# A change to a kernel

A Trainium2 kernel in raw Bass. Each change is traced through the code before it is run; then its result is given, and at the end why.

## The inputs

From the reference program:

~~~python
D_MODEL = 1024
BATCH = 1
SEQ = 512
DEPTH = 2
D_MIX = D_MODEL
W_CONV = D_MIX // 4
W_GLA = D_MIX // 4
W_MLA = D_MIX // 4
W_CFM = D_MIX // 4
SC_WIDTH = 3
GLA_HEADS = 4
GLA_DV = W_GLA // GLA_HEADS
GLA_DK = GLA_DV // 2
GLA_LOWRANK = 16
GLA_TAU = 16.0
GLA_CHUNK = 64
MLA_HEADS = 4
MLA_V_DIM = W_MLA // MLA_HEADS
MLA_NOPE = 64
MLA_ROPE = 32
MLA_Q_RANK = 256
MLA_KV_RANK = 128
ROPE_BASE = 10000.0
Q_BLOCK = 128
CFM_WIDTH = 31
D_FF = 2816
FFN_CONV_WIDTH = 3
DN_ALPHA = (2.0 * DEPTH) ** 0.25
DN_BETA = (8.0 * DEPTH) ** -0.25
EPS = 1e-5
SPLIT_SIZES = (
    W_CONV, W_CONV, W_CONV,
    GLA_HEADS * GLA_DK, GLA_HEADS * GLA_DK, W_GLA, W_GLA,
    GLA_LOWRANK, GLA_LOWRANK,
    MLA_Q_RANK, MLA_KV_RANK, MLA_ROPE,
    2 * W_CFM,
)
D_IN = sum(SPLIT_SIZES)
DEPTH_2 = 1
CTX_LEN = 256
GRID_W = 64
MIX_W = 2 * D_MODEL
SSD_HEADDIM = 64
SSD_W = 3 * MIX_W // 4
SSD_HEADS = SSD_W // SSD_HEADDIM
SSD_GROUPS = 4
SSD_HPG = SSD_HEADS // SSD_GROUPS
SSD_STATE = 128
def setup_inputs(seed=0):
    out = dict(first_inputs(seed))
    for name, value in second_inputs(seed + 1).items():
        if name != "x":
            out[name + "_2"] = value
    return out
def setup_inputs(seed=0):
    import zlib
    import numpy as np
    out = dict(_drawn_inputs(seed))
    spreads = {}
    factors = {'b_gla_a': 8.0,
     'g_gla_head': 6.704,
     'g_mla_q': 6.305,
     'g_mla_kv': 4.272,
     'g_cfm_ln': 5.17,
     'b_cfm_ln': 4.92,
     'g_branch': 3.417,
     'ctx_2': 7.158,
     'c_ctx_2': 8.0,
     'b_mod_2': 2.88,
     'norm1_w_2': 5.312,
     'norm2_w_2': 3.384,
     'conv_b_2': 21.996,
     'd_skip_2': 35.232,
     'ssd_norm_w_2': 6.205,
     'pool_scale_2': 2.799,
     'router_b_2': 6.975,
     'b1_2': 24.877,
     'b2_2': 64.0,
     'final_norm_w_2': 8.148}
    for name, (base, spread) in spreads.items():
        noise = np.random.default_rng([zlib.crc32(name.encode()), seed]).standard_normal(out[name].shape)
        drawn = base * np.exp(spread * noise) if base else spread * noise
        out[name] = jnp.asarray(drawn.astype(out[name].dtype))
    for name, factor in factors.items():
        out[name] = (out[name] * factor).astype(out[name].dtype)
    return out
~~~

## The kernel

This version passes the check below. Parts that the changes do not touch are left out, as marked.

~~~python
from contextlib import ExitStack
import numpy as np
import concourse.bass as bass
from concourse import mybir
P = 128
T = 512
TB = T // P
D = 1024
KD = D // P
DEPTH = 2
D_FF = 2816
KF = D_FF // P
# ... lines 13 to 15 left out
NOPE = 64
ROPE = 32
MIX = 256
# ... lines 19 to 23 left out
GRID_W = 64
GRID_ROWS = T // GRID_W
POOL_WINDOWS = (2, 4, 8, 16)
POOL_PAD = max(POOL_WINDOWS) // 2
# ... lines 28 to 32 left out
SSD_HEADS = GROUPS * HPG
HEAD_W = 64
SSD_W = SSD_HEADS * HEAD_W
GW = HPG * HEAD_W
XC = SSD_W // P
# ... lines 38 to 41 left out
SPLITS = 6
# ... lines 43 to 54 left out
RING = 8
TILE = 1024
TWO_PI = 2.0 * np.pi
WORK = 26016
# ... lines 59 to 74 left out
def offsets(spec, start=0):
    out, at = {}, start
# ... lines 77 to 93 left out
class Count:
    def __init__(self, key, found, prefix=()):
        self.key, self.found, self.prefix, self.n = key, found, prefix, 0
    def note(self, *name):
        self.found[self.prefix + name] = (self.key, self.n)
    def up(self, *names):
        self.n += 1
        for name in names:
            self.note(*name)
        return 1
# ... lines 104 to 107 left out
def build(nc, io, marks, found):
    with ExitStack() as ctx:
        def sb(name, shape, dt=F32):
# ... lines 111 to 113 left out
        pe_done, act_done, dve_done = sem("pe_done"), sem("act_done"), sem("dve_done")
# ... lines 115 to 118 left out
        s_bias = sem("expert_biases_loaded")
# ... lines 120 to 134 left out
        s_res = sem("residual_moved")
        s_used = sem("weight_tile_used")
        s_tile = [sem(f"weight_slot{r}_loaded") for r in range(RING)]
        bank_pairs = [ctx.enter_context(nc.psum_tensor(f"bank{i}", [P, 1024], F32)) for i in range(4)]
        banks = [bank_pairs[i // 2][:, i % 2 * 512:(i % 2 + 1) * 512] for i in range(8)]
# ... lines 140 to 144 left out
        ring = sb("ring", [P, RING, TILE])
        hT = sb("hT", [P, KD, T])
        x_at = -(-nc.sbuf_base // 32) * 32
        xT = sb("xT", [P, KD, T])
        sq = sb("sq", [P, KD, T])
        rows_sb = sb("rows", [P, NROWS])
        csil = sb("csil", [P, 16])
        modv = sb("modv", [P, 48, 2])
        gains = sb("gains", [P, 3, KD])
# ... lines 154 to 160 stand in the diff
        def const(name):
            a, n = CONST_AT[name]
            return consts[:, a:a + n]
        def col(l, name, i=0):
            a = COMMON_AT[name][0] if l is None else at_ + l * LAYER_N + LAYER_AT[name][0]
            return cols[:, a + i:a + i + 1]
        def col2(name, i=0, n=1):
            a = BLOCK2_AT[name][0] + i
            return cols[:, a:a + n]
# ... lines 170 to 173 left out
        def region(n):
            place[0] += n
            assert place[0] <= WORK, place
            return work[:, place[0] - n:place[0]]
# ... lines 178 to 217 left out
        split_parts += [nc.alloc_sbuf_tensor_at(f"split_part{2 + i}", [P, TILE], F32R,
                                                offset=x_at + 4 * (KD * T + i * TILE))[:] for i in range(4)]
# ... lines 220 to 225 left out
        y_start = place[0]
# ... lines 227 to 232 left out
        xw, xs = region(SSD_W), region(SSD_W)
# ... lines 234 to 242 left out
        b_t = sq[:, 0:GROUPS, :]
        c_t = sq[:, GROUPS:2 * GROUPS, :]
        hc = work[:, seg_at:seg_at + KD * CTX].rearrange("p (k t) -> p k t", t=CTX)
        conv_x = xw[:, 0:2 * T].rearrange("p (r t) -> p r t", t=T)
        conv_c = xs[:, 0:2 * CTX].rearrange("p (r t) -> p r t", t=CTX)
        pad_x = padc[:].rearrange("p a t -> p (a t)")[:, 0:2 * (T + 4)].rearrange("p (r t) -> p r t", t=T + 4)
# ... lines 249 to 255 stand in the diff
        pooled = work[:, xw_at + 2 * T:xw_at + 6 * T].rearrange("p (r t) -> p r t", t=T)
        pool_raw = [a[:].rearrange("p a t -> p (a t)")[:, i * T:(i + 1) * T] for a in (padc, pads) for i in range(2)]
        def squares(width):
            if width == T:
                return sq[:]
            return hT[:, 0:KD * width // T, :].rearrange("p k t -> p (k t)").rearrange("p (k t) -> p k t", t=width)
# ... lines 262 to 270 left out
        w_parts = [nc.alloc_sbuf_tensor_at(f"w_part{i}", [P, TILE], F32R, offset=x_at + 4 * i * TILE)[:] for i in range(8)]
        w_parts += [parts(f"w_part{8 + i}", 1, TILE)[:, 0, :] for i in range(2 * SPLITS - 8)]
        w_hi, w_lo = w_parts[0::2], w_parts[1::2]
        biases = parts("biases", 1, 3 * D)[:, 0, :]
# ... lines 275 to 282 left out
        biases_raw = work[:, raw_at:raw_at + 3 * D]
# ... lines 284 to 308 left out
        def when(*name):
            return marks[name][1] if marks is not None else 1
        def reached(*name):
            return (sems[marks[name][0]], marks[name][1]) if marks is not None else (pe_done, 1)
# ... lines 313 to 321 left out
        def bank_of(*name):
            return banks[marks[("bank",) + name][1] if marks is not None else 0]
        @block.sync
        def _(sp):
# ... lines 326 to 330 left out
            sp.dma_start(pos_i[64:128, :], io["positions"].to_broadcast([64, T])).then_inc(s_pos, 16)
            sp.dma_start(rows_sb[:], io["rows"].to_broadcast([P, NROWS])).then_inc(s_pos, 16)
            n_tiles = io["wstream"].shape[0]
            for n in range(n_tiles):
                if n >= RING:
                    sp.wait_ge(s_used, n + 1 - RING)
                sp.dma_start(ring[:, n % RING, :], io["wstream"][tile_at(n)]).then_inc(s_tile[n % RING], 16)
# ... lines 338 to 342 left out
            def load(e, t, signal, count):
# ... lines 344 to 349 left out
                sp.dma_start(ring[:, t % RING, :], src).then_inc(s_tile[t % RING], 16)
# ... lines 351 to 363 left out
            last = blocks_but_last(sp)
# ... lines 365 to 367 left out
            sp.wait_ge(s_put, last * 16 + 16)
# ... lines 369 to 371 left out
            sp.dma_start(io["out"].rearrange("p (k t) -> p k t", t=T), xT[:]).then_inc(s_out, 16)
            sp.wait_ge(s_out, 16)
        @block.gpsimd
        def _(pool):
# ... lines 376 to 379 left out
            did = Count("pool", found)
# ... lines 381 to 383 left out
            pool.wait_ge(pe_done, when("full", "up", DEPTH - 1, KF - 1, 1))
            pool.dma_start(hc, io["ctx"].rearrange("p (k t) -> p k t", t=CTX)).then_inc(s_ctx, 16)
            pool.wait_ge(act_done, when("norm_out", ("ln2", DEPTH - 1), KD - 1))
            pool.dma_start(residual.rearrange("p (k t) -> p k t", t=T), hT[:]).then_inc(s_res, 16)
# ... lines 388 to 394 stand in the diff
                    pool.dma_start(biases_raw[half * 32:half * 32 + 32, at:at + n], io[name]).then_inc(s_bias, 16)
            nc.gpsimd.iota(slot_row, pattern=[[P, TB]], base=T, channel_multiplier=1,
                           allow_small_or_imprecise_dtypes=True).then_inc(pool_done, did.up())
            nc.gpsimd.iota(token_row, pattern=[[P, TB]], base=-T, channel_multiplier=1,
# ... lines 399 to 404 left out
            pool.wait_ge(pe_done, when("full", "out2", KD - 1))
# ... lines 406 to 439 left out
            pool.wait_ge(dve_done, when("biases"))
# ... lines 441 to 471 left out
            last = blocks_but_last(pool)
# ... lines 473 to 476 left out
        def _(pe):
            did = Count("pe", found)
            state = {"job": 0, "tile": 0, "pending": 0, "stream": 0, "mod": 0}
            holder = [None] * 8
            def bank(*name):
                b = state["job"] % 8
                state["job"] += 1
                if holder[b] is not None:
                    pe.wait_ge(*reached("free", *holder[b]))
                holder[b] = name
                found[("bank",) + name] = ("bank", b)
                return banks[b]
            def mm(out, l, r, start, stop, *full):
                ins = nc.tensor.matmul(out, l, r, start=start, stop=stop)
                if full:
                    ins.then_inc(pe_done, did.up(("full",) + full))
                elif state["pending"]:
                    ins.then_inc(s_used, state["pending"])
                    state["pending"] = 0
            def loaded(index):
                n = state["tile"]
                state["tile"] += 1
                found[("tile", n)] = ("tile", index)
                pe.wait_ge(s_tile[n % RING], 16 * (n // RING + 1))
                return ring[:, n % RING, :]
            def tile():
                if state["stream"] == MOD_AT:
                    state["stream"] += 6 * KD
                state["stream"] += 1
                return loaded(state["stream"] - 1)
            def modulation(c):
                out = bank("mod_rows", c)
                pe.wait_ge(act_done, when("csil"))
                first = state["tile"] % RING
# ... lines 511 to 523 left out
            def modulation_turned(c):
                pe.wait_ge(act_done, when("mod_rows_kept", c))
                out = bank("mod", c)
                for i in range(4):
                    ins = nc.tensor.transpose(out[:, i * P:(i + 1) * P], mod_rows[:, c % 2, i * P:(i + 1) * P], ident)
                ins.then_inc(pe_done, did.up(("full", "mod", c)))
            def used(n=1):
                state["pending"] += n
# ... lines 532 to 557 left out
            def running(kind, tag, src, k, ready):
                if k == 0:
                    state[kind] = bank(kind, tag)
                pe.wait_ge(*reached(*ready, k))
                mm(state[kind][:], ones_d, src[:, k, :], k == 0, k == KD - 1, *((kind, tag) if k == KD - 1 else ()))
# ... lines 563 to 579 left out
            ident, ones, ones_mix, ones_d = const("ident"), const("ones"), const("ones_mix"), const("ones_d")
            norm(("in",), xT, 0, KD, ones_d)
            for l in range(DEPTH):
# ... lines 583 to 697 left out
                first = state["stream"]
# ... lines 699 to 709 left out
                def first_pair():
                    (hi0, lo0), (hi1, lo1) = split_tile(0), split_tile(1)
                    outs = [bank("up", l, 0, v) for v in range(2)]
# ... lines 713 to 729 left out
                def up(t, c, v):
                    hi, lo = split_tile(t)
                    pe.wait_ge(dve_done, when("w_lo", l, t))
                    out = bank("up", l, c, v)
                    for k in range(KD):
                        three(out, hi, lo, h_hi, h_lo, k, k, k == 0, k == KD - 1,
                              *(("up", l, c, v) if k == KD - 1 else ()))
                    did.note("split_used", l, t)
                    used()
                def down(t, p, m):
                    hi, lo = split_tile(t)
                    pe.wait_ge(dve_done, when("w_lo", l, t))
                    out = bank("down", l, p, m)
                    for c in range(8 * p, min(8 * p + 8, KF)):
                        if m == 0:
                            pe.wait_ge(dve_done, when("act_ff", l, c))
                        last = c in (8 * p + 7, KF - 1)
# ... lines 747 to 773 left out
            def turn(c):
                for kind, n, src in (("x", TB, conv_x[:, c % 2] if c < XC else b_t[:, c - XC]),
# ... lines 776 to 778 left out
                    for b in range(n):
                        ins = nc.tensor.transpose(out[:, b * P:(b + 1) * P], src[:, b * P:(b + 1) * P], ident)
                    ins.then_inc(pe_done, did.up(("full", "tok", kind, c)))
# ... lines 782 to 802 left out
            def pool_projection(g):
                w = loaded(after_conv + z_tiles + g).rearrange("p (k m) -> p k m", m=P)
                chunks(("pool", g), lambda k: w[:, k, :], lambda k: xT[:, k, :], KD)
                used()
            def gate_projection(cg, b):
                out = bank("z", cg, b)
                for k in range(KD):
                    if b == 0 and k % 2 == 0:
                        state["z", k // 2] = loaded(after_conv + 4 * cg + k // 2).rearrange("p (k n) -> p k n", n=512)
                    mm(out[:], xT[:, k, b * P:(b + 1) * P], state["z", k // 2][:, k % 2, :], k == 0, k == KD - 1,
                       *(("z", cg, b) if k == KD - 1 else ()))
                if b == TB - 1:
                    used(4)
            pool_projection(0)
            pe.wait_ge(dve_done, when("la"))
            out = bank("cs")
            for b in range(NB):
                for d, tri in enumerate((const("upto"), const("from"))):
                    a = b * DT_W + d * SSD_HEADS
                    mm(out[:, a:a + SSD_HEADS], tri, la[:, b, d * SSD_HEADS:(d + 1) * SSD_HEADS], True, True,
# ... lines 823 to 829 stand in the diff
            for s, (d, kind, b) in enumerate(SCAN):
                if kind == "c" and s in POOL_BEFORE:
                    pool_projection(POOL_BEFORE[s])
                if kind == "x":
                    c_of = lambda g: c_t[:, g, b * P:(b + 1) * P]
                    out = bank("cb", s)
                    for g in range(GROUPS):
                        mm(out[:, g * P:(g + 1) * P], b_t[:, g, b * P:(b + 1) * P], c_of(g), True, True,
# ... lines 838 to 840 left out
                    gate_projection(*divmod(s - 2 * CB, TB))
                    def segments(g):
                        pe.wait_ge(dve_done, when("seg_in", s, g))
                        for half in range(2):
                            mm(bank("seg", s, g, half)[:, 0:GW], const(("after", "before")[d]),
# ... lines 846 to 854 left out
                    for g in range(GROUPS):
                        if g == 0:
                            pe.wait_ge(dve_done, when("state", SCAN_PREV[s]))
                        mm(bank("yoff", s, g)[:, 0:GW], c_of(g), states[:, d, g * GW:(g + 1) * GW], True, True,
# ... lines 859 to 864 left out
                pe.wait_ge(dve_done, when("xw", s))
                for g in range(GROUPS):
                    src = (btok if kind == "x" else bctx)[:, b, g * P:(g + 1) * P]
                    mm(bank("st", s, g)[:, 0:GW], src, xw[:, g * GW:(g + 1) * GW], True, True, "st", s, g)
# ... lines 869 to 903 stand in the diff
            for b in range(TB):
                mm(out[:, b * EXPERTS:(b + 1) * EXPERTS], logits_t[:, b * P:(b + 1) * P], idents, True, True,
                   *(("logits",) if b == TB - 1 else ()))
            for b in range(TB):
                for half in range(2):
                    out = bank("h2t", b, half)
                    for k in range(4):
                        ins = nc.tensor.transpose(out[:, k * P:(k + 1) * P],
                                                  xT[:, half * 4 + k, b * P:(b + 1) * P], ident)
                    ins.then_inc(pe_done, did.up(("full", "h2t", b, half)))
            pe.wait_ge(dve_done, when("chosen"))
            out = bank("rank")
            for b in range(TB + 1):
                for c in range(min(b + 1, TB)):
                    mm(out[:, b * EXPERTS:(b + 1) * EXPERTS], const("before") if c == b else ones, chosen[:, c, :],
                       c == 0, c == min(b, TB - 1), *(("rank",) if (b, c) == (TB, TB - 1) else ()))
            assert state["stream"] == io["wstream"].shape[0] - PAD_TILES
            for b in range(8):
                if holder[b] is not None:
                    pe.wait_ge(*reached("free", *holder[b]))
                    holder[b] = None
            assert state["pending"] == 0
            def meta_of_slots():
                for b in range(TB):
                    ins = nc.tensor.matmul(banks[7][:, 0:4], pick[:, b, :], picks_e[:, b, :], start=b == 0,
                                           stop=b == TB - 1)
                return ins
            def x_turned(half):
                out = banks[(6, 0)[half]]
                for k in range(4):
                    ins = nc.tensor.transpose(out[:, k * P:(k + 1) * P],
                                              block_rows[:, (half * 4 + k) * P:(half * 4 + k + 1) * P], ident)
                return ins
            def first_x_of_slots(half):
                out = banks[(6, 0)[half]]
                for k in range(4):
                    c = half * 4 + k
                    for b in range(TB):
                        ins = nc.tensor.matmul(out[:, k * P:(k + 1) * P], h2[:, b, c * P:(c + 1) * P],
                                               pick_first[:, b, :].bitcast(F32), start=b == 0, stop=b == TB - 1)
                ins.then_inc(pe_done, did.up(("first_x_t", half)))
# ... lines 945 to 948 left out
            for i in range(2):
                ins = nc.tensor.matmul(banks[5][0:1, i * P:(i + 1) * P], tab[:, i:i + 1], ident, start=True, stop=True)
            ins.then_inc(pe_done, did.up(("table_turned",)))
            first_x_of_slots(1)
            pe.wait_ge(dve_done, when("picks_e"))
            for b in range(TB):
                ins = nc.tensor.matmul(banks[7][:, 0:4], pick_first[:, b, :], picks_e_first[:, b, :], start=b == 0,
                                       stop=b == TB - 1)
            ins.then_inc(pe_done, did.up(("first_meta",)))
            pe.wait_ge(dve_done, when("table"))
            pe.wait_ge(dve_done, when("first_xg_kept"))
            pe.wait_ge(dve_done, when("biases"))
            pe.wait_ge(pool_done, when("second_pick"))
            def expert_block(i, more):
                turn_did = Count("pe", found, ("moe" if more else "moe_last",))
                def bias(out, at):
                    for n in range(2):
                        ins = nc.tensor.matmul(out[n][:], sel, biases[:, at + n * 512:at + (n + 1) * 512], start=True,
                                               stop=False)
                    return ins
                def product(t, left_hi, left_lo, out, k):
                    pe.wait_ge(s_lo, i * MOE_TILES + (t + 1))
                    hi, lo = w_hi[t % SPLITS], w_lo[t % SPLITS]
                    for p, (l, r) in enumerate(((left_hi, hi), (left_hi, lo), (left_lo, hi))):
                        for n in range(2):
                            ins = nc.tensor.matmul(out[n][:], l[:, k, :], r[:, n * 512:(n + 1) * 512], start=False,
                                                   stop=(k, p) == (KD - 1, 2))
                    ins.then_inc(s_freed, 1)
                def act_turned(half):
                    pe.wait_ge(moe_dve_done, in_turn(i, "act", half, more=more))
                    for k in range(4):
                        ins = nc.tensor.transpose(banks[6 + half][:, k * P:(k + 1) * P],
# ... lines 981 to 1014 left out
            last = blocks_but_last(pe)
# ... lines 1016 to 1035 left out
        def _(act):
            did = Count("act", found)
            norms = []
            def deviation(tag, eps="eps", width=T, scale=1.0, out=None):
# ... lines 1040 to 1047 left out
                nc.scalar.activation(out, bank_of("var", tag)[:, 0:width], ACT.Sqrt, bias=const(eps),
                    scale=scale).then_inc(act_done, did.up(("free", "var", tag), ("deviation", tag)))
# ... lines 1050 to 1351 left out
            nc.scalar.activation(flat(cs), bank_of("cs")[:, 0:NB * DT_W], ACT.Copy).then_inc(act_done,
# ... lines 1353 to 1361 left out
            for s, (d, kind, b) in enumerate(SCAN):
                if s in POOL_BEFORE:
                    pool_out(POOL_BEFORE[s])
                if kind == "x":
                    i = s - 2 * CB
                    act.wait_ge(s_res, 16)
                    act.wait_ge(pe_done, when("full", "z", *divmod(i, TB)))
                    act.wait_ge(act_done, did.n)
                    nc.scalar.activation(hT[:, i, :], bank_of("z", *divmod(i, TB))[:], ACT.Copy).then_inc(act_done,
# ... lines 1371 to 1382 left out
            for i in range(Z_BESIDE):
                act.wait_ge(act_done, did.n)
                nc.scalar.activation(hT[:, i, :], hT[:, i, :], ACT.Silu).then_inc(act_done, did.up(("z_silu", i)))
            act.wait_ge(dve_done, when("pool_pads"))
            for g in range(4):
                if g >= 2:
                    act.wait_ge(dve_done, when("pooled", g - 2))
                act.wait_ge(act_done, did.n)
                nc.scalar.activation(pool_in[:, g % 2, :, POOL_PAD:POOL_PAD + GRID_W], pool_raw[g].rearrange("p (r t) -> p r t", t=GRID_W), ACT.Copy).then_inc(act_done, did.up(("pool_kept", g)))
            def row_squares(b):
                act.wait_ge(dve_done, when("gated", Z_BESIDE + b))
                act.wait_ge(act_done, did.n)
                nc.scalar.activation(sq[:, 0:3, :].rearrange("p k t -> p (k t)"), ytok[:, b, :], ACT.Square,
                    accum_out=sumsq[:, b:b + 1]).then_inc(act_done, did.up())
            for i in range(Z_BESIDE, SSD_W // 512 * TB):
                act.wait_ge(dve_done, when("gated", i - 2) if i >= Z_BESIDE + 2 else when("scan_done"))
                act.wait_ge(pe_done, when("full", "z", *divmod(i, TB)))
                act.wait_ge(act_done, did.n)
                nc.scalar.activation(zs[:, i % 2, :], bank_of("z", *divmod(i, TB))[:], ACT.Silu).then_inc(act_done,
                    did.up(("free", "z") + divmod(i, TB), ("z_silu", i)))
                if i > Z_BESIDE:
                    row_squares(i - 1 - Z_BESIDE)
            row_squares(TB - 1)
# ... lines 1406 to 1428 stand in the diff
                if b == TB // 2:
                    act.wait_ge(dve_done, when("logits_less_max"))
                    act.wait_ge(act_done, did.n)
                    nc.scalar.activation(gate, gate, ACT.Exp).then_inc(act_done, did.up(("gate_exp",)))
                for half in range(2):
                    act.wait_ge(pe_done, when("full", "h2t", b, half))
                    act.wait_ge(act_done, did.n)
                    nc.scalar.activation(h2[:, b, half * 512:(half + 1) * 512], bank_of("h2t", b, half),
                        ACT.Copy).then_inc(act_done, did.up(("h2_row", b, half), ("free", "h2t", b, half)))
            n_tiles = io["wstream"].shape[0]
            by_slot = lambda b: banks[b].rearrange("p (k s) -> p k s", s=P)
            def round_tile(i, t):
                act.wait_ge(s_tile[t % RING], i * (16 * MOE_TILES // RING) + 16 * (n_tiles // RING + t // RING + 1))
                if t >= SPLITS:
                    act.wait_ge(s_freed, i * MOE_TILES + (t + 1 - SPLITS))
                nc.scalar.activation(w_hi[t % SPLITS], ring[:, t % RING, :], ACT.Copy).then_inc(s_hi, 1)
            act.wait_ge(pe_done, when("full", "h2t", TB - 1, 1))
            act.wait_ge(dve_done, when("normed_all", ("x2",)))
            for t in range(SPLITS):
                act.wait_ge(s_tile[t % RING], 16 * (n_tiles // RING + t // RING + 1))
                nc.scalar.activation(w_hi[t % SPLITS], ring[:, t % RING, :], ACT.Copy).then_inc(s_hi, 1)
            for half in range(2):
                act.wait_ge(pe_done, when("first_x_t", half))
                nc.scalar.activation(xg_hi[:, 4 * half:4 * half + 4, :], by_slot((6, 0)[half]),
                    ACT.Copy).then_inc(act_done, did.up(("first_xg_hi", half)))
            act.wait_ge(pe_done, when("first_meta"))
            nc.scalar.activation(meta, banks[7][:, 0:4], ACT.Copy).then_inc(act_done, did.up(("first_meta_kept",)))
            act.wait_ge(dve_done, when("table"))
            act.wait_ge(pool_done, when("first_route"))
            def expert_block(i, more):
                turn_did = Count("act", found, ("moe" if more else "moe_last",))
                def sigmoid(half):
                    act.wait_ge(moe_dve_done, in_turn(i, "g_part", half, more=more))
                    nc.scalar.activation(sig, g_part, ACT.Sigmoid, scale=SWIGLU_ALPHA).then_inc(moe_act_done,
                        turn_did.up(("sig", half)))
                def round_act(half):
                    act.wait_ge(moe_pe_done, in_turn(i, "act_t", half, more=more))
                    nc.scalar.activation(act_hi[:, 4 * half:4 * half + 4, :], by_slot(6 + half),
                        ACT.Copy).then_inc(moe_act_done, turn_did.up(("act_hi", half)))
# ... lines 1468 to 1470 left out
                if more:
                    act.wait_ge(moe_pe_done, in_turn(i, "meta", more=more))
                    nc.scalar.activation(meta, banks[7][:, 0:4], ACT.Copy).then_inc(moe_act_done,
# ... lines 1474 to 1493 left out
                for n in range(2):
                    nc.scalar.activation(y_slot[:, n * 512:(n + 1) * 512], banks[4 + n], ACT.Copy,
                        scale=gate_cur).then_inc(moe_act_done, turn_did.up(("y_kept", n)))
                if more:
                    turn_did.close()
            last = blocks_but_last(act)
# ... lines 1500 to 1508 left out
        def _(dve):
# ... lines 1510 to 1628 left out
                    nc.vector.tensor_copy(qc[0:NOPE, h, :], src[0:NOPE, :]).then_inc(dve_done, did.up(("free", "qh",
                        l, h)))
# ... lines 1631 to 1945 left out
            nc.vector.tensor_tensor(wdec[:], wdec[:], dt[:], ALU.mult).then_inc(dve_done, did.up(("free", "total")))
# ... lines 1947 to 1950 left out
            for s, (d, kind, b) in enumerate(SCAN):
# ... lines 1952 to 2028 left out
                first = s < 2
# ... lines 2030 to 2033 left out
                for g in range(GROUPS):
# ... lines 2035 to 2037 left out
                    if first:
                        dve.wait_ge(dve_done, did.n)
                        nc.vector.tensor_copy(st, src).then_inc(dve_done, did.up(("free", "st", s, g), ("state", s)))
                    else:
                        dve.wait_ge(dve_done, did.n)
                        nc.vector.tensor_tensor(st, st, src, ALU.add).then_inc(dve_done, did.up(("free", "st", s, g),
                            ("state", s)))
# ... lines 2045 to 2054 left out
            def pool_window(g):
# ... lines 2056 to 2059 left out
                lo, hi = POOL_PAD - window // 2 + 1, POOL_PAD + GRID_W + window // 2 - 1
# ... lines 2061 to 2064 left out
                while 2 * half < window:
                    lo, hi = lo + half, hi - half
                    dve.wait_ge(dve_done, did.n)
                    nc.vector.tensor_tensor(pool_s[:, 1 - cur, :, lo:hi], pool_s[:, cur, :, lo - half:hi - half],
                        pool_s[:, cur, :, lo + half:hi + half], ALU.add).then_inc(dve_done, did.up())
# ... lines 2070 to 2076 left out
                nc.vector.tensor_tensor(pooled[:, g, :].rearrange("p (r t) -> p r t", t=GRID_W), pool_s[:,
                    1 - cur, :, inner], u[:, :, inner], ALU.subtract).then_inc(dve_done, did.up(("pooled", g)))
# ... lines 2079 to 2084 left out
            gated(Z_BESIDE + 2), gated(Z_BESIDE + 3)
            dve.wait_ge(act_done, when("tok_dev"))
            nc.vector.reciprocal(rs_tok[:], rs_tok[:]).then_inc(dve_done, did.up())
            for b in range(TB):
# ... lines 2089 to 2108 stand in the diff
            nc.vector.memset(logits[:, :, EXPERTS:], NO_LOGIT).then_inc(dve_done, did.up())
            nc.vector.memset(sought[:, :, TOP_K:], NO_LOGIT).then_inc(dve_done, did.up())
            nc.vector.memset(picks[:, :, :, 3:4].bitcast(F32), 0.0).then_inc(dve_done, did.up())
            dve.wait_ge(pe_done, when("full", "router"))
# ... lines 2113 to 2120 left out
            for b in range(TB):
# ... lines 2122 to 2126 left out
                nc.vector.tensor_scalar(gate[:, b, :], logits[:, b, 0:EXPERTS], top8[:, b, 0:1], None,
                    ALU.subtract).then_inc(dve_done, did.up(("logits_less_max",)))
# ... lines 2129 to 2220 left out
            for half in range(2):
                c = slice(4 * half, 4 * half + 4)
                dve.wait_ge(act_done, when("first_xg_hi", half))
                nc.vector.tensor_tensor(xg_lo[:, c, :], by_slot((6, 0)[half]), xg_hi[:, c, :].bitcast(F32),
                    ALU.subtract).then_inc(dve_done, did.up(("first_xg_kept",)))
            for t in range(SPLITS // 2, SPLITS):
                rest_of_first_tile(t)
            def expert_block(i, more):
# ... lines 2229 to 2243 left out
                def rest_of_act(half):
                    c = slice(4 * half, 4 * half + 4)
                    dve.wait_ge(moe_act_done, in_turn(i, "act_hi", half, more=more))
                    nc.vector.tensor_tensor(act_lo[:, c, :], by_slot(6 + half), act_hi[:, c, :].bitcast(F32),
                        ALU.subtract).then_inc(moe_dve_done, turn_did.up(("act_lo", half)))
# ... lines 2249 to 2261 left out
                if more:
                    for half in range(2):
                        c = slice(4 * half, 4 * half + 4)
                        dve.wait_ge(moe_act_done, in_turn(i, "xg_hi", half, more=more))
                        nc.vector.tensor_tensor(xg_lo[:, c, :], by_slot((6, 0)[half]), xg_hi[:, c, :].bitcast(F32),
                            ALU.subtract).then_inc(moe_dve_done, turn_did.up(("xg_kept", half)))
# ... lines 2268 to 2271 left out
            last = blocks_but_last(dve)
            with dve.Fori(0, last) as i:
                expert_block(i, True)
            expert_block(last, False)
            dve.wait_ge(moe_pool_done, in_turn(last, "gate_cur", more=False))
            nc.vector.tensor_scalar(last_rows, iota, row_next, None, ALU.is_equal).then_inc(dve_done,
                did.up(("last_rows",)))
            for m in range(KD):
                dve.wait_ge(pe_done, when("full", "sums", m))
                nc.vector.scalar_tensor_tensor(out=hT[:, m, :], in0=bank_of("sums", m), scalar=modv[:, 5 * KD + m, 0:1],
# ... lines 2282 to 2287 stand in the diff
for _p in range(FFN_PARTS):
    _cs = range(8 * _p + (_p > 0), min(8 * _p + 9, KF))
    FFN_SEQ += [("up", _c, _v) for _c in _cs for _v in range(2)]
# ... lines 2291 to 2295 left out
for _l in range(DEPTH):
    MOD_AT_SPOT["var", ("ln1", _l)] = _l * (len(MOD_BEHIND) + 1)
    MOD_TURNED_AT[_l, 3] = _l * (len(MOD_BEHIND) + 1)
    for _i, _t in enumerate(MOD_BEHIND):
        MOD_AT_SPOT[_l, _t] = _l * (len(MOD_BEHIND) + 1) + 1 + _i
        MOD_TURNED_AT[_l, _t + 3] = _l * (len(MOD_BEHIND) + 1) + 1 + _i
assert DEPTH * (len(MOD_BEHIND) + 1) == MOD_CHUNKS
# ... lines 2303 to 2308 left out
PAD_TILES = 5
# ... lines 2310 to 2330 left out
    full = -(-k // 8) * 8
# ... lines 2332 to 2336 left out
def layer_tiles(inp, l):
    w = inp["w_in"][l]
    zeros = lambda n: np.zeros((D, n), w.dtype)
    cut, at = {}, 0
# ... lines 2341 to 2354 left out
    up = np.zeros((P, 512), w.dtype)
# ... lines 2356 to 2387 left out
def layout(inputs):
# ... lines 2389 to 2403 left out
    return {"x": np.ascontiguousarray(inp["x"][0].T.reshape(KD, P, T).transpose(1, 0, 2).reshape(P, KD * T)),
            "positions": inp["positions"], "cols": np.concatenate(cols, 1), "consts": constants(),
            "wstream": np.concatenate(tiles, 0), "iota": np.tile(np.arange(T, dtype=np.float32), (P, 1)),
# ... lines 2407 to 2410 left out
def kernel(**inputs):
# ... lines 2412 to 2414 left out
    def program(marks):
        nc = _bacc.Bacc("TRN2", target_bir_lowering=False, num_devices=1)
        io = {n: nc.dram_tensor(f"in_{n}", a.shape, mybir.dt.from_np(a.dtype), kind="ExternalInput").ap()
              for n, a in arrays.items()}
        io["out"] = nc.dram_tensor("out_h", (P, KD * T), F32, kind="ExternalOutput").ap()
        found = {}
# ... lines 2421 to 2426 left out
~~~

## The check

Each version is built for the chip and then run in the instruction-level simulator with its race detector on. The run must end, and the outputs must be finite and agree with the reference within bounds. A version can fail by a data race, a semaphore race, a deadlock, NaN or inf, wrong values, a read of memory that it has not written, or a refusal by the build. The simulator fills memory that was never written with NaN and refuses most reads of bytes that still belong to an earlier tile.

## Change 1, to the kernel above

~~~diff
--- before.py
+++ after.py
@@ -154,7 +154,9 @@
         rstd = sb("rstd", [P, 2, T])
         turn_tables = sb("turn_tables", [P, 2, T])
         cos_t, sin_t = turn_tables[:, 0, :], turn_tables[:, 1, :]
+        padc_at = -(-nc.sbuf_base // 32) * 32
         padc = sb("padc", [P, 2, T + CFM_TAPS - 1])
+        pads_at = -(-nc.sbuf_base // 32) * 32
         pads = sb("pads", [P, 2, T + 2])
         work_at = -(-nc.sbuf_base // 32) * 32
         work = sb("work", [P, WORK])
@@ -249,7 +251,14 @@
         pad_c = pads[:].rearrange("p a t -> p (a t)")[:, 0:2 * (CTX + 4)].rearrange("p (r t) -> p r t", t=CTX + 4)
         zs = xw[:, 0:2 * T].rearrange("p (r t) -> p r t", t=T)
         sumsq = sb("sumsq", [P, TB])
-        mixed = work[:, 0:(XC + 4) * T].rearrange("p (c t) -> p c t", t=T)
+        def rounded(name, at):
+            return nc.alloc_sbuf_tensor_at(name, [P, T], F32R, offset=at)[:]
+        mixed_hi = [rounded(f"mixed_hi{k}", work_at + 4 * k * T) for k in range(MIXED)]
+        lo_at = [at + 4 * i * T for at, n in ((work_at + 4 * (y_start + TB * SSD_W), 4), (work_at + 4 * (WORK - 6 * T), 6),
+                                              (padc_at, 2), (pads_at, 2), (x_at + 4 * 6 * T, 2)) for i in range(n)]
+        mixed_lo = [rounded(f"mixed_lo{k}", at) for k, at in enumerate(lo_at)]
+        out2_hi, out2_lo = ([rounded(f"out2_{('hi', 'lo')[o]}{i}", x_at + 4 * (2 * i + o) * T) for i in range(3)]
+                            for o in range(2))
         dt_t = states[:, 0, 0:NB * P]
         pool_in = states[:, 0, 0:2 * GRID_ROWS * 80].rearrange("p (r g t) -> p r g t", r=2, g=GRID_ROWS)
         pool_s = states[:, 1, 0:2 * GRID_ROWS * 80].rearrange("p (r g t) -> p r g t", r=2, g=GRID_ROWS)
@@ -388,7 +397,7 @@
             pool.wait_ge(s_res, 16)
             pool.wait_ge(dve_done, when("gated", Z_BESIDE - 1))
             pool.dma_start(hT[:], residual.rearrange("p (k t) -> p k t", t=T)).then_inc(s_res, 16)
-            pool.wait_ge(pe_done, when("full", "yt", XC - 1))
+            pool.wait_ge(pe_done, when("full", "yt", MIXED_ORDER[-1]))
             pool.dma_start(iota, io["iota"]).then_inc(s_iota, 16)
             for half in range(2):
                 for at, name, n in ((0, "b1", 2 * D), (2 * D, "b2", D)):
@@ -823,7 +832,7 @@
                        *(("cs",) if (b, d) == (NB - 1, 1) else ()))
             mm(bank("total")[:, 0:NB * DT_W], ones, la.rearrange("p b n -> p (b n)"), True, True, "total")
             pool_projection(1)
-            for i in range(PAD_TILES):
+            for i in range(PAD_TILES - PADS_LATE):
                 loaded(io["wstream"].shape[0] - PAD_TILES + i)
                 used()
             pe.wait_ge(act_done, when("conv_out", "x", XC + 2 * GROUPS - 1))
@@ -869,35 +878,82 @@
             for i in range(Z_BESIDE, SSD_W // 512 * TB):
                 gate_projection(*divmod(i, TB))
             w = loaded(after_conv + z_tiles + 4)
+            def bank_in(b, *name):
+                if holder[b] is not None:
+                    pe.wait_ge(*reached("free", *holder[b]))
+                holder[b] = name
+                found[("bank",) + name] = ("bank", b)
+                return banks[b]
             for g in range(4):
                 pe.wait_ge(dve_done, when("pooled", g))
-                mm(bank("poolw", g)[:], w[:, g * P:(g + 1) * P], pooled[:, g, :], True, True, "poolw", g)
+                out = bank_in(4 + g, "poolw", g)
+                for t in range(0, T, MIX):
+                    mm(out[:, t:t + MIX], w[:, g * P:(g + 1) * P], pooled[:, g, t:t + MIX], True, True,
+                       *(("poolw", g) if t + MIX == T else ()))
             used()
             state["stream"] = after_conv + z_tiles + 5
             for b in range(TB):
                 pe.wait_ge(dve_done, when("ynormed", b))
-            for c in range(XC):
-                out = bank("yt", c)
+            def yt(i):
+                c = MIXED_ORDER[i]
+                out = bank_in(4 + i % 4, "yt", c)
                 for b in range(TB):
                     ins = nc.tensor.transpose(out[:, b * P:(b + 1) * P], ytok[:, b, c * P:(c + 1) * P], ident)
+                    if b == 0 and state["pending"]:
+                        ins.then_inc(s_used, state["pending"])
+                        state["pending"] = 0
                 ins.then_inc(pe_done, did.up(("full", "yt", c)))
-            for m in range(KD):
-                out = bank("out2", m)
-                for k in range(XC + 4):
-                    if k % 8 == 0:
-                        w = tile().rearrange("p (k m) -> p k m", m=P)
-                    if m == 0:
-                        pe.wait_ge(act_done, when("mixed", k))
-                    mm(out[:], w[:, k % 8, :], mixed[:, k, :], k == 0, k == XC + 3,
-                       *(("out2", m) if k == XC + 3 else ()))
-                    if k % 8 == 7:
-                        used()
-                if m > 0:
-                    running("var", ("x2",), sq, m - 1, ("square", ("x2",)))
-            running("var", ("x2",), sq, KD - 1, ("square", ("x2",)))
+            def out2_var(m):
+                pe.wait_ge(*reached("square", ("x2",), m))
+                mm(state["var"][:], ones_d, sq[:, m, :], m == 0, m == KD - 1, *((("var", ("x2",))) if m == KD - 1 else ()))
+            def out2_products(half, outs, j, i):
+                k, n = MIXED_ORDER[i], half * MIXED + i
+                pe.wait_ge(act_done, when("out2_hi", n))
+                pe.wait_ge(dve_done, when("out2_lo", n))
+                if half == 0 and j == 0:
+                    pe.wait_ge(dve_done, when("mixed", k))
+                hi, lo = (a[n % 3][:, j * P:(j + 1) * P] for a in (out2_hi, out2_lo))
+                last = i == MIXED - 1
+                mm(outs[j][:], hi, mixed_hi[k], i == 0, False)
+                mm(outs[j][:], lo, mixed_hi[k], False, False)
+                mm(outs[j][:], hi, mixed_lo[k], False, last, *(("out2", 4 * half + j) if last else ()))
+                if j == 3:
+                    did.note("out2_used", n)
+            base = state["stream"]
+            yt(TURN_AHEAD)
+            for half in range(2):
+                outs = [bank_in(4 * half + j, "out2", 4 * half + j) for j in range(4)]
+                if half == 1:
+                    state["var"] = bank_in(0, "var", ("x2",))
+                for i, k in enumerate(MIXED_ORDER):
+                    if i % 8 == 0:
+                        assert state["tile"] % 4 == 0
+                        found[("out2_tiles", half, i // 8)] = ("tile", state["tile"])
+                        for j in range(4):
+                            loaded(base + 2 * (4 * half + j) + k // 8)
+                    if i < MIXED - 2:
+                        for j in range(4):
+                            out2_products(half, outs, j, i)
+                    if i == 7:
+                        used(4)
+                    if half == 0 and i + TURN_AHEAD + 1 < MIXED:
+                        yt(i + TURN_AHEAD + 1)
+                    if half == 1 and i in (4, 6, 8, 10):
+                        out2_var((i - 4) // 2)
+                for j in range(4):
+                    for i in (MIXED - 2, MIXED - 1):
+                        out2_products(half, outs, j, i)
+                used(4)
+            state["stream"] = base + 2 * KD
+            for m in range(4, KD):
+                out2_var(m)
+            state["job"] = 1
             w = tile().rearrange("p (k m) -> p k m", m=P)
             columns(("router",), w, lambda k: xT[:, k, :], EXPERTS, T, ("norm_out", ("x2",)))
             used()
+            for i in range(PAD_TILES - PADS_LATE, PAD_TILES):
+                loaded(io["wstream"].shape[0] - PAD_TILES + i)
+                used()
             pe.wait_ge(dve_done, when("logits_t"))
             pe.wait_ge(pool_done, when("idents"))
             out = bank("logits")
@@ -1406,23 +1462,46 @@
             act.wait_ge(act_done, did.n)
             nc.scalar.activation(rs_tok[:], sumsq[:], ACT.Sqrt, bias=const("eps2"),
                 scale=1.0 / SSD_W).then_inc(act_done, did.up(("tok_dev",)))
-            for g in range(4):
-                act.wait_ge(pe_done, when("full", "poolw", g))
-                act.wait_ge(act_done, did.n)
-                nc.scalar.activation(mixed[:, XC + g, :], bank_of("poolw", g)[:], ACT.Copy, scale=col2("pool_scale",
-                    g)).then_inc(act_done, did.up(("free", "poolw", g), ("mixed", XC + g)))
-            for c in range(XC):
-                act.wait_ge(pe_done, when("full", "yt", c))
-                act.wait_ge(act_done, did.n)
-                nc.scalar.activation(mixed[:, c, :], bank_of("yt", c)[:], ACT.Copy, scale=col2("ssd_norm_w",
-                    c)).then_inc(act_done, did.up(("free", "yt", c), ("mixed", c)))
-            act.wait_ge(s_bias, 64)
-            act.wait_ge(dve_done, when("biases_cleared"))
-            nc.scalar.activation(biases[0:64, :], biases_raw[0:64, :], ACT.Copy).then_inc(act_done, did.up(("biases_hi",)))
-            for k in range(KD):
+            def round_out2(n):
+                half, i = divmod(n, MIXED)
+                k, first = MIXED_ORDER[i], when("out2_tiles", half, i // 8)
+                for j in range(4):
+                    act.wait_ge(s_tile[(first + j) % RING], 16 * ((first + j) // RING + 1))
+                if n >= 3:
+                    act.wait_ge(pe_done, when("out2_used", n - 3))
+                r = first % RING
+                nc.scalar.activation(out2_hi[n % 3].rearrange("p (j m) -> p j m", m=P),
+                    ring[:, r:r + 4, k % 8 * P:(k % 8 + 1) * P], ACT.Copy).then_inc(act_done, did.up(("out2_hi", n)))
+            def round_mixed(i):
+                k = MIXED_ORDER[i]
+                name, scale = (("poolw", k - XC), col2("pool_scale", k - XC)) if k >= XC else (("yt", k),
+                    col2("ssd_norm_w", k))
+                act.wait_ge(pe_done, when("full", *name))
+                nc.scalar.activation(mixed_hi[k], bank_of(*name)[:], ACT.Copy, scale=scale).then_inc(act_done,
+                    did.up(("mixed_hi", k)))
+            def square_out(k):
                 act.wait_ge(dve_done, when("mixer_out", k))
                 nc.scalar.activation(sq[:, k, :], hT[:, k, :], ACT.Square).then_inc(act_done, did.up(("square",
                     ("x2",), k)))
+            for g in range(4):
+                act.wait_ge(pe_done, when("full", "z", *divmod(SSD_W // 512 * TB - 1, TB)))
+                round_mixed(g)
+                if g < 3:
+                    round_out2(g)
+            for n in range(2 * MIXED):
+                if n + TURN_AHEAD < MIXED:
+                    round_mixed(n + TURN_AHEAD)
+                if n + 3 < 2 * MIXED:
+                    round_out2(n + 3)
+                if n == MIXED - 2:
+                    act.wait_ge(s_bias, 64)
+                    act.wait_ge(dve_done, when("biases_cleared"))
+                    nc.scalar.activation(biases[0:64, :], biases_raw[0:64, :], ACT.Copy).then_inc(act_done,
+                        did.up(("biases_hi",)))
+                if n in (MIXED + 3, MIXED + 5, MIXED + 7, MIXED + 9):
+                    square_out((n - MIXED - 3) // 2)
+            for k in range(4, KD):
+                square_out(k)
             deviation(("x2",), "eps2")
             shifted(("x2",), xT, xT, KD, lambda k: modv[:, 3 * KD + k, 0:1])
             for b in range(TB):
@@ -2089,20 +2168,50 @@
                 dve.wait_ge(dve_done, did.n)
                 nc.vector.tensor_scalar(ytok[:, b, :], ytok[:, b, :], rs_tok[:, b:b + 1], None,
                     ALU.mult).then_inc(dve_done, did.up(("ynormed", b)))
-            dve.wait_ge(pe_done, when("full", "yt", XC - 1))
-            nc.vector.memset(biases.bitcast(F32), 0.0).then_inc(dve_done, did.up(("biases_cleared",)))
-            for m in range(KD):
-                if m == 0:
-                    dve.wait_ge(s_res, 32)
-                if m == 1:
+            def rest_of_out2(n):
+                half, i = divmod(n, MIXED)
+                k, first = MIXED_ORDER[i], when("out2_tiles", half, i // 8)
+                r = first % RING
+                dve.wait_ge(act_done, when("out2_hi", n))
+                nc.vector.tensor_tensor(out2_lo[n % 3].rearrange("p (j m) -> p j m", m=P),
+                    ring[:, r:r + 4, k % 8 * P:(k % 8 + 1) * P],
+                    out2_hi[n % 3].bitcast(F32).rearrange("p (j m) -> p j m", m=P), ALU.subtract).then_inc(dve_done,
+                    did.up(("out2_lo", n)))
+            def rest_of_mixed(i):
+                k = MIXED_ORDER[i]
+                name, scale = (("poolw", k - XC), col2("pool_scale", k - XC)) if k >= XC else (("yt", k),
+                    col2("ssd_norm_w", k))
+                dve.wait_ge(act_done, when("mixed_hi", k))
+                nc.vector.scalar_tensor_tensor(out=mixed_lo[k], in0=bank_of(*name)[:], scalar=scale,
+                    in1=mixed_hi[k].bitcast(F32), op0=ALU.mult, op1=ALU.subtract).then_inc(dve_done,
+                    did.up(("mixed", k), ("free",) + name))
+            def mixer_out(m):
+                dve.wait_ge(pe_done, when("full", "out2", m))
+                nc.vector.scalar_tensor_tensor(out=hT[:, m, :], in0=bank_of("out2", m)[:], scalar=modv[:, 2 * KD + m,
+                    0:1], in1=hT[:, m, :], op0=ALU.mult, op1=ALU.add).then_inc(dve_done, did.up(("free", "out2", m),
+                    ("mixer_out", m)))
+            dve.wait_ge(dve_done, did.n)
+            for g in range(4):
+                rest_of_mixed(g)
+                if g < 3:
+                    rest_of_out2(g)
+            dve.wait_ge(s_res, 32)
+            for n in range(2 * MIXED):
+                if n + TURN_AHEAD < MIXED:
+                    rest_of_mixed(n + TURN_AHEAD)
+                if n + 3 < 2 * MIXED:
+                    rest_of_out2(n + 3)
+                if n == MIXED - TURN_AHEAD:
+                    dve.wait_ge(pe_done, when("full", "yt", MIXED_ORDER[-1]))
+                    nc.vector.memset(biases.bitcast(F32), 0.0).then_inc(dve_done, did.up(("biases_cleared",)))
+                if n in (MIXED + 1, MIXED + 2, MIXED + 3, MIXED + 4):
+                    mixer_out(n - MIXED - 1)
+                if n == MIXED + 8:
                     dve.wait_ge(act_done, when("biases_hi"))
                     nc.vector.tensor_tensor(biases[32:64, :], biases_raw[32:64, :], biases[32:64, :].bitcast(F32),
                         ALU.subtract).then_inc(dve_done, did.up(("biases",)))
-                dve.wait_ge(pe_done, when("full", "out2", m))
-                dve.wait_ge(dve_done, did.n)
-                nc.vector.scalar_tensor_tensor(out=hT[:, m, :], in0=bank_of("out2", m)[:], scalar=modv[:, 2 * KD + m,
-                    0:1], in1=hT[:, m, :], op0=ALU.mult, op1=ALU.add).then_inc(dve_done, did.up(("free", "out2", m),
-                    ("mixer_out", m)))
+            for m in range(4, KD):
+                mixer_out(m)
             rms_scaled(("x2",), xT, hT, lambda k: gains[:, 2, k:k + 1])
             dve.wait_ge(pe_done, when("full", "out2", KD - 1))
             dve.wait_ge(dve_done, did.n)
@@ -2282,6 +2391,10 @@
                     in1=hT[:, m, :], op0=ALU.mult, op1=ALU.add).then_inc(dve_done, did.up(("summed", m),
                     ("free", "sums", m)))
             rms_scaled(("final",), xT, hT, lambda k: col2("final_w", k))
+MIXED = XC + 4
+MIXED_ORDER = list(range(XC, XC + 4)) + list(range(8, XC)) + list(range(8))
+TURN_AHEAD = 4
+PADS_LATE = 3
 MOD_AT = DEPTH * (len(PROJ) + 4 + KD + 2 * KF + -(-KF // 8) * KD)
 FFN_PARTS = -(-KF // 8)
 FFN_SEQ = []
~~~

### Trace

1. Hunks in order.
 - Allocation: adds `padc_at` and `pads_at`.
 - Aliases: `mixed` becomes 16 `mixed_hi` F32R tiles over `work`. The 16 `mixed_lo` tiles lie over `work`, `padc`, `pads` and xT chunks 6 and 7. Three `out2_hi`/`out2_lo` pairs lie over xT chunks 0 to 5.
 - Pool: the bias and iota DMAs wait on the turn of `MIXED_ORDER[-1]`.
 - PE pads: `PAD_TILES - PADS_LATE` = 2 early, 3 late.
 - PE projection: `bank_in` with fixed banks, turns interleaved, two halves of four outputs, three products per k, and the mark `out2_used`.
 - ACT: `round_out2`, `round_mixed`, `square_out`.
 - DVE: `rest_of_out2`, `rest_of_mixed`, `mixer_out`, with the biases moved.
 - Constants: MIXED, MIXED_ORDER, TURN_AHEAD and PADS_LATE.

2. Shapes. SSD_W is 1536 (the inputs give 3·2048/4), so XC = 12 and MIXED = 16. MIXED_ORDER is 12, 13, 14, 15, 8, 9, 10, 11, 0..7. `lo_at` has 4+6+2+2+2 = 16 entries, matching. `padc` holds two rows of at least 512 floats, and `pads` holds 1028 floats against 1024 needed. These fit.

3. Is xT dead when `out2_hi` is written? Its remaining readers are the pool and gate projections. ACT waits `when("full", "z", *divmod(SSD_W // 512 * TB - 1, TB))`, which is z 11, the last gate projection. PE matmuls complete in program order, as the Trainium skill's TensorE page states, so the earlier pool projections are covered too. The DVE write of `out2_lo` follows `out2_hi` on ACT. This closes.

4. Are the `mixed_lo` bytes in `padc`/`pads` free? The printed readers of `pool_raw` are ACT's `pool_kept` copies. `rest_of_mixed` waits for `mixed_hi`, a later ACT increment, so those reads precede it. The tail of `work` (`WORK - 6 * T`) and `raw_at` sit in left-out lines; nothing is claimed about them.

5. Banks for poolw and yt. poolw g takes bank 4+g, and yt(i) takes 4+i%4. `rest_of_mixed` gives `("free",) + name` after the DVE read, and that read waited for ACT's read of the same bank. So ACT and DVE reads of one bank are ordered, and the next PE writer waits for the free mark. This also closes.

6. Weight tiles. For i < 8 the order needs k//8 = 1, for i ≥ 8 it needs 0, and `loaded(base + 2 * (4 * half + j) + k // 8)` follows that. `used(4)` after i = 7 is released by a later PE instruction. By then PE has waited for `out2_hi` and `out2_lo` of n ≤ 7, so ACT's and DVE's reads of those ring slots are over. Ring reuse is ordered.

7. Now the triple buffer `out2_hi[n % 3]`. The writer is `round_out2(n)`, guarded by `act.wait_ge(pe_done, when("out2_used", n - 3))`. The mark is set by `did.note("out2_used", n)` at the end of `out2_products` when j == 3. What count does it hold?
 - `Count.note` stores `self.n` unchanged; only `up` adds 1.
 - In `mm`, `pe_done` is raised only `if full`.
 - The three products carry no `full` for i < 15; the last has one only when `last`.
 So for an ordinary n the mark is the count of whatever earlier instruction last raised `pe_done`. It does not cover the products just issued. The older `split_used` differs: its note follows an `mm` that carries `("up", l, c, v)`.

8. First trip, half 0, n = 0. Before the loop PE runs `yt(TURN_AHEAD)`, which is yt(4), raising the count to, say, Y. Products j = 0..3 for i = 0 then read `out2_hi[0]` and `out2_lo[0]` with no increment. The note therefore stores Y, and `yt(5)` comes only after it.
 On ACT, loop n = 0 does `round_mixed(4)`, which waits `full yt` for k = 8, the same count Y. Then it does `round_out2(3)`, waiting `out2_used` 0 = Y, and writes `out2_hi[0]`. Y is reached when yt(4) finishes, before the first out2 product has run.

9. Could another wait order it? ACT in that trip waits for yt(4) and for the weight tiles' semaphores, which need only loading. Both come before the products or are independent of them. On DVE, `rest_of_out2(3)` waits only for `out2_hi` 3, so `out2_lo[0]` is rewritten under the same weak order. PE's wait `when("out2_hi", n)` asks for a minimum count and does not hold the writer back. Nothing orders ACT's write of n = 3 with PE's read of n = 0.

10. Middle trip, n = 5: the last increment before its note is yt(9), issued after the i = 4 products. So `out2_used` 5 proves product 4 finished, not product 5, yet `round_out2(8)` overwrites slot 2, which product 5 reads. Every middle trip is one product short.

11. Half 1 is worse. PE does `bank_in(0, "var", ("x2",))` before any product; `holder[0]` is ("out2", 0), so it waits for the free from `mixer_out(0)`. DVE reaches that at n = 17, after `rest_of_out2(20)`, which needs `out2_hi` 20, guarded by `out2_used` 17.
 Is that a cycle? The note for n = 17 falls before any half-1 increment, since `out2_var` starts at i = 4. It equals the count of `full out2 3`, already reached, so ACT proceeds and no deadlock follows.
 The price is that n = 19 and n = 20 land in slots 1 and 2 before PE has read 16 and 17 from them. PE then multiplies the wrong weights, even without the race being reported.

12. Last trips: n = 14 notes after `full out2 2`, while its own j = 3 products are unincremented, so the gap is again present. n = 15 at j = 3 carries `full`, so that one is exact.

13. The rest. `state["var"]` is set before `out2_var` and `square_out` precedes each use. Biases: the memset waits for the last turn, ACT rounds at n = 14 after `biases_cleared` (DVE n = 12), and DVE subtracts at n = 24 after `biases_hi`. `mm(ones_d, sq…)` is an ordinary accumulation in bank 0 with its own start. The scalar_tensor_tensor takes one PSUM input, which the skill's PSUM page allows.

14. Weighing. The `out2_used` mark leaves the write of `out2_hi` n+3 unordered with PE's reads of n on every schedule, from n = 3 on. Wrong values follow in half 1, later than the first unordered pair. A race detector should meet the half-0 overwrite of `out2_hi[0]` first. The forecast is a data race between ACT's rounding write and PE's stationary read, with wrong values as the secondary expectation.

Verdict before the run: it fails with a data race (chance of passing: 5 in 100).

### Result

The version failed with a data race.

~~~text
RaceCondition: Single-core race (core 0)
WRITE(out2_hi0_91) without proper synchronization with prior op READ(out2_hi0_91) which is DVE instruction #1696, but this WRITE is only synchronized with DVE instructions through #1695.
Prior Instruction I-17813 : DVE TensorTensor wait:S[act_done]>=1001 out=[dt.float32r@out2_lo0_94_set:[[512, 128], [1, 512]]] in=[dt.float32@sb_ring_set+4608:[[8192, 128], [1024, 4], [1, 128]], dt.float32@out2_hi0_91_set:[[512, 128], [1, 512]]] op=AluOpType.subtract  update:S[dve_done]++1
Current Instruction I-13045 : ACT Activation wait:S[pe_done]>=674 out=[dt.float32r@out2_hi0_91_set:[[512, 128], [1, 512]]] in=[dt.float32@sb_ring_set+4992:[[8192, 128], [1024, 4], [1, 128]], 0, 1, 0] func=ActivationFunctionType.Copy  update:S[act_done]++1
  Fil
~~~

## Trying a fix

Steps 7 and 8 found it. The ACT write's `pe_done` >= 674 is the early mark for `round_out2(3)`. Product 0, which waits for DVE #1696 (`rest_of_out2(0)`, itself waiting `act_done` >= 1001), is uncounted, so only DVE #1695 is covered. An exact mark must move step 11's bank wait.

~~~diff
--- before.py
+++ after.py
@@ -917,5 +917,6 @@
                 mm(outs[j][:], hi, mixed_hi[k], i == 0, False)
                 mm(outs[j][:], lo, mixed_hi[k], False, False)
-                mm(outs[j][:], hi, mixed_lo[k], False, last, *(("out2", 4 * half + j) if last else ()))
+                mm(outs[j][:], hi, mixed_lo[k], False, last,
+                   *(("out2", 4 * half + j) if last else ("out2_used", n) if j == 3 else ()))
                 if j == 3:
                     did.note("out2_used", n)
@@ -924,6 +925,4 @@
             for half in range(2):
                 outs = [bank_in(4 * half + j, "out2", 4 * half + j) for j in range(4)]
-                if half == 1:
-                    state["var"] = bank_in(0, "var", ("x2",))
                 for i, k in enumerate(MIXED_ORDER):
                     if i % 8 == 0:
@@ -939,4 +938,6 @@
                     if half == 0 and i + TURN_AHEAD + 1 < MIXED:
                         yt(i + TURN_AHEAD + 1)
+                    if half == 1 and i == 4:
+                        state["var"] = bank_in(0, "var", ("x2",))
                     if half == 1 and i in (4, 6, 8, 10):
                         out2_var((i - 4) // 2)
~~~

Each `out2_used` n now counts product n's last matmul, which follows the waits for `out2_hi` and `out2_lo` n, so PE and DVE reads precede the overwrite. Left in place, the bank 0 wait would deadlock: `mixer_out(0)` follows `rest_of_out2(20)`, which needs product 17. At i == 4 products 16 to 20 are issued, which also covers `square_out(0)`'s need of product 19. The main risk is an overlap in left-out regions, such as the `work` tail or `biases_raw`, hidden until now. Chance of passing: 77 in 100.

The patched version passed the check.

The run confirms that the exact marks and the later bank wait pass together; neither was run alone, nor the patched version on a chip. The patch cures the fault: rounding stays three products ahead, but waits for real reads. "must move step 11's bank wait" is too strong: by the code, calling `mixer_out` from n = 16, ahead of `rest_of_out2(19)`, would also break the cycle. The forecast's overlap risk guessed at left-out lines.

## Why change 1 failed

A noted mark guards a buffer only if the count that it stores is reached by an increment on the last reader, or on an instruction ordered after it; `note` adds nothing. Before the change PE read the weights straight from `ring`, and `s_used` rose on a later PE matmul, so no rounded copy needed guarding. A chip is harmed: by the code, `out2_hi` 19 and 20 overwrite 16 and 17 before PE reads them.

The trace in hindsight. Steps 7 and 8 decided it.

Step 14 is false in its pair, "a data race between ACT's rounding write and PE's stationary read": the reported prior op is DVE's subtract reading `out2_hi0`. Its "from n = 3 on" also overreaches: the mark of n = 15, which step 12 rightly calls exact, does order the write of n = 18. Step 9 looked at the rewriting of `out2_lo` and missed that read.

Step 10, "Every middle trip is one product short", is false: the last turn, yt(15), follows the products of i = 10, so the mark of n = 12 misses products 11 and 12, and n = 13 misses three. In half 1 the mark does not move until the closing products, since `out2_var` increments only at m = KD-1.

Step 11's overwriting of unread weights is absent from the patched version. Step 4's `raw_at` doubt rested on left-out lines; the patched version settles it in the simulator only.

To carry over. When a buffer's reuse is guarded by a noted mark, check that the increment which reaches the mark is on the last reader or on an instruction ordered after it, and that it also follows the other engines' readers, unless the writer waits for those separately. Where the mark is made exact, recheck any bank wait placed ahead of those readers for a cycle.
